# A change to a kernel

A Trainium2 kernel in raw Bass. Each change is traced through the code before it is run; then its result is given, and at the end why.

## The inputs

From the reference program:

~~~python
D_MODEL = 1024
BATCH = 1
SEQ = 256
DEPTH = 2
HEAD_DIM = 64
BLOCK = 128
A_Q_HEADS = 8
A_KV_HEADS = 2
A_GROUP = A_Q_HEADS // A_KV_HEADS
A_WINDOW = 128
B_HEADS = 8
C_HEADS = 16
C_PATTERNS = ((128, 1), (512, 4), (2048, 16))
MEM_LEN = 256
X_HEADS = 4
X_HEAD_DIM = D_MODEL // X_HEADS
D_FF = 2816
RMS_EPS = 1e-6
A_Q_W = A_Q_HEADS * HEAD_DIM
A_KV_W = A_KV_HEADS * HEAD_DIM
B_W = B_HEADS * HEAD_DIM
EVEN_IN = A_Q_W + 2 * A_KV_W + 3 * B_W
EVEN_MIX = A_Q_W + B_W
ODD_IN = 3 * C_HEADS * HEAD_DIM
ODD_MIX = C_HEADS * HEAD_DIM
EPS = 1e-6
A_HEADS = 8
A_DHEAD = 64
A_QK = A_HEADS * 2 * A_DHEAD
A_V = A_HEADS * 2 * A_DHEAD
Q_BLOCK = 128
M_HEADS = 8
M_DQK = 64
M_DV = 128
M_QK = M_HEADS * M_DQK
M_V = M_HEADS * M_DV
CONV_K = 4
CHUNK = 64
F_BIAS_OFFSET = 3.0
FFN_SCALE = 0.5
SPLIT_SIZES = [A_QK, A_QK, A_V, M_QK, M_QK, M_V, M_V, M_HEADS, M_HEADS, 2 * D_MODEL]
SPLIT_IDX = [int(v) for v in np.cumsum(SPLIT_SIZES)[:-1]]
C_IN = int(sum(SPLIT_SIZES))
def setup_inputs(seed=0):
    out = dict(first_inputs(seed))
    for name, value in second_inputs(seed + 1).items():
        if name != "x":
            out[name + "_2"] = value
    return out
def setup_inputs(seed=0):
    import zlib
    import numpy as np
    out = dict(_drawn_inputs(seed))
    spreads = {}
    factors = {'ffn1_norm': 2.839,
     'ev_q_gain': 8.0,
     'ev_k_gain': 8.0,
     'od_q_gain': 8.0,
     'od_k_gain': 8.0,
     'xa_norm': 8.0,
     'xa_mem_norm': 7.409,
     'xa_q_gain': 8.0,
     'xa_k_gain': 8.0,
     'ffn2_norm': 3.619,
     'attn_lam_q1_2': 34.71,
     'conv_b_2': 32.739,
     'igate_b_2': 200.0,
     'gate_b_2': 64.0,
     'ffn2_norm_post_2': 19.989,
     'ev_sinks': 8.0,
     'ffn1_norm_pre_2': 8.0,
     'ffn1_norm_post_2': 8.0,
     'mix_norm_pre_2': 5.994,
     'attn_lam_q2_2': 7.668,
     'attn_lam_k2_2': 8.0,
     'attn_norm_w_2': 8.0,
     'fgate_b_2': 4.374,
     'mlstm_norm_w_2': 8.0,
     'mix_norm_post_2': 8.0,
     'ffn2_norm_pre_2': 5.098}
    for name, (base, spread) in spreads.items():
        noise = np.random.default_rng([zlib.crc32(name.encode()), seed]).standard_normal(out[name].shape)
        drawn = base * np.exp(spread * noise) if base else spread * noise
        out[name] = __import__('jax').numpy.asarray(drawn.astype(out[name].dtype))
    for name, factor in factors.items():
        out[name] = (out[name] * factor).astype(out[name].dtype)
    return out
~~~

## The kernel

This version passes the check below. Parts that the changes do not touch are left out, as marked.

~~~python
import math
from contextlib import ExitStack
import numpy as np
import concourse.bass as bass
from concourse import mybir
F32 = mybir.dt.float32
F32R = mybir.dt.float32r
ALU = mybir.AluOpType
ACT = mybir.ActivationFunctionType
AX = mybir.AxisListType
P = 128
D = 1024
T = 256
C = D // P
DFF = 2816
FJ = DFF // P
HD = 64
# ... lines 18 to 20 left out
RING = 6
AHEAD = 4
# ... lines 23 to 30 left out
    at, n = {}, 0
# ... lines 32 to 41 left out
        at[name] = n
        n += k
    return at, n
VEC, NVEC = vec_columns()
def const_columns():
    at, n = {}, 0
    for name, k in (("ones", P), ("halves", 32), ("pairs", P), ("whole", P), ("ident", P), ("after", P), ("strict", 384), ("future", 384),
                    ("causal", 384)):
        at[name] = n
# ... lines 51 to 73 left out
    both = [np.ascontiguousarray(np.concatenate(b, 1).astype(np.float32)) for b in (biasa, biasc)]
# ... lines 75 to 86 left out
    def next(self, sem, k=1):
        self.count[sem] = self.count.get(sem, 0) + k
        return self.count[sem]
    def so_far(self, sem):
        return self.count.get(sem, 0)
def build(nc, stream_d, x_d, mem_d, vec_d, con_d, biasa_d, biasc_d, heads_d, out_d, stages=STAGES):
    total = sum(TILES[s] for s, _ in stages)
    with ExitStack() as ctx:
# ... lines 95 to 109 left out
        mem = v2[:, :, :].rearrange("p b n -> p (b n)").rearrange("p (c t) -> p c t", t=T)
# ... lines 111 to 114 left out
        rstd = {"x": sb("rstd_x", [P, T]), "m": sb("rstd_m", [P, T])}
# ... lines 116 to 136 left out
        bank = [ctx.enter_context(nc.psum_tensor(f"bank{i}", [P, 512], F32)) for i in range(8)]
        W_BANKS = (5, 7)
        STAT = 6
# ... lines 140 to 146 left out
        after = con[:, CON["after"]:CON["after"] + P]
# ... lines 148 to 155 left out
        hi_split, lo_split, tile_mm, acc_done = sem("hi_split"), sem("lo_split"), sem("tile_mm"), sem("acc_done")
# ... lines 157 to 159 left out
        x_ready, sq_made, sq_first, sq_second = sem("x_ready"), sem("sq_made"), sem("sq_first"), sem("sq_second")
        ss_ready, root_ready, rstd_ready = sem("ss_ready"), sem("root_ready"), sem("rstd_ready")
        norm_hi, norm_lo, mem_hi, mem_lo = sem("norm_hi"), sem("norm_lo"), sem("mem_hi"), sem("mem_lo")
        rcol_mm, rcol_ready = sem("rcol_mm"), sem("rcol_ready")
        w_evac, v_ready = sem("w_evac"), sem("v_ready")
        hsq, hss, hroot, hrecip, h_bc, qk_ready = (sem("hsq"), sem("hss"), sem("hroot"), sem("hrecip"), sem("h_bc"),
# ... lines 166 to 185 left out
        def groups_of(kind):
            if kind == "even":
                return [dict(maps=[([t], [4], slice(HD * m, HD * m + HD), t + 4 * m) for m in range(2)],
                             outs=[(m, HD * m, HD, HD * m, 0) for m in range(2)], dst=[t]) for t in range(4)]
            if kind == "odd":
                return [dict(maps=[([t], [8 + t], slice(HD * m, HD * m + HD), 2 * t + m) for m in range(2)],
                             outs=[(m, P * t + HD * m, HD, HD * m, 0) for m in range(2)], dst=[t]) for t in range(8)]
            if kind == "xa":
                return [dict(maps=[([8 + 2 * h, 9 + 2 * h], [2 * h, 2 * h + 1], slice(0, P), None)],
                             outs=[(0, T * h + P * m, P, 0, T * m) for m in range(2)], dst=[2 * h, 2 * h + 1])
                        for h in range(4)]
# ... lines 197 to 202 stand in the diff
                return causal
            first = bias_tile[kind]
            return z[:, first:first + (12 if kind == "even" else 24), :].rearrange("p a t -> p (a t)")[:, 384 * i:384 * i + 384]
        def spans(kind):
            return ((0, T), (T, 2 * T)) if kind == "xa" else ((0, P), (P, 3 * P))
        def diff_scale(layer):
            return 1.0 - (0.8 - 0.6 * math.exp(-0.3 * layer))
        def head_norm_of(name, i, layer):
            if name in ("evq", "odq"):
                return halves, False, [gain(name)] * 2, 1.0, 1
            if name in ("evk", "odk"):
# ... lines 214 to 221 left out
        def batch_of(name, i):
            return (0, True) if name in ("evk", "xaq", "xak") else (i % 2, i % 2 == 1)
        def rows_of(name):
            return 32 if name == "evk" else P
# ... lines 226 to 231 left out
        def before(kind, layer):
            def hs(name, i, a, b):
                return ("hs", name, i, layer, a, b)
            def hn(name, i, a, b):
                return ("hn", name, i, layer, a, b)
# ... lines 237 to 257 stand in the diff
            if kind == "xa":
                def q(i):
                    return ("xaq", i, 8 + 2 * i, 9 + 2 * i)
                def k(i):
# ... lines 262 to 271 stand in the diff
            if kind == "even":
                return [[("w", "a", "x", 5 + 2 * g), ("w", "a", "x", 6 + 2 * g)] for g in range(4)]
            if kind == "odd":
                out = [[("vh", "a", "x", v, (g + 1) // 2, (g + 1) % 2)] for g in range(7)] + [[]]
                out[0].append(("hn", "odk", 3, layer, 14, 15))
                out[1].insert(0, ("hb", "odk", layer, ((2, 12, 13), (3, 14, 15))))
                return out
            if kind == "xa":
                k3 = ("xak", 3, layer, 6, 7)
                return [[("hs", *k3), ("vh", "b", "m", v, 0, 1), ("hn", *k3)]] + [[("v", "b", "m", v, g)] for g in range(1, 4)]
# ... lines 282 to 312 left out
        def _(sp):
# ... lines 314 to 328 left out
            for c in range(C):
                sp.wait_ge(x_ready, x_updates - C + c + 1)
# ... lines 331 to 333 left out
        def _(pe):
            t = Tally()
            at = [0]
            turn = [0]
            last_read = [None, None]
            qk_of = {}
            evac_of = {}
            v_of = {}
            v_out = [None]
            tail_out = {}
            att = [None]
# ... lines 345 to 352 left out
            def w_tile(n, slot, out, hi, lo, ready=None):
# ... lines 354 to 361 left out
                return last.then_inc(tile_mm, 1)
            def pair_tile(n, slot, out, two, ready=None):
# ... lines 364 to 372 left out
                return mm(out, wh, both, False, True).then_inc(tile_mm, 1)
            def w_bank(read_by, count):
                k = turn[0] % 2
                turn[0] += 1
                if last_read[k]:
# ... lines 378 to 393 stand in the diff
                        slot = (n + i) % RING
                        wh, wl = w_hi[:, slot, c * P:(c + 1) * P], w_lo[:, slot, c * P:(c + 1) * P]
                        mm(outs[i][:, 0:T], wh, hi[:, c, :], c == 0, False)
                        mm(outs[i][:, 0:T], wh, lo[:, c, :], False, False)
                        last = mm(outs[i][:, 0:T], wl, hi[:, c, :], False, c == C - 1)
                        if c == C - 1:
                            last.then_inc(tile_mm, 1)
                at[0] += 3
            def w_next(buf, read_by, where=None):
                if where is None:
                    out = w_bank(read_by, 1)
                else:
                    out = bank[where]
                    t.next(read_by)
                w_tile(at[0], at[0] % RING, out[:, 0:T], *act_of[buf], fresh.pop(buf, None))
                at[0] += 1
            def v_half(buf, half):
# ... lines 411 to 425 left out
                last.then_inc(tile_mm, 1)
                at[0] += 1
            def sum_squares(stat=STAT):
                if t.next(root_ready) > 1:
                    pe.wait_ge(root_ready, t.so_far(root_ready) - 1)
                if t.so_far(sq_first) == 0:
                    pe.wait_ge(con_loaded, 32)
                pe.wait_ge(sq_first, t.next(sq_first))
                mm(bank[stat][:, 0:T], ones, sq[:, 0, :], True, False)
                pe.wait_ge(sq_second, t.next(sq_second))
                mm(bank[stat][:, 0:T], ones, sq[:, C // 2, :], False, True).then_inc(ss_ready, 1)
                t.next(rstd_ready)
                t.next(sq_made, C)
# ... lines 439 to 453 left out
            def ffn(k, after_mixer):
# ... lines 455 to 457 left out
                def first_three():
                    outs = [bank[i] for i in (*ffn_banks(0, after_mixer), ffn_banks(1, after_mixer)[0])]
                    for i in range(3):
                        wait_split(n0 + i)
                    for c in range(C):
                        ready(c)
                        both = a_of[0][:, c, :, :].rearrange("p a t -> p (a t)")
                        for i in range(3):
# ... lines 466 to 469 left out
                            if c == C - 1:
                                last.then_inc(tile_mm, 1)
# ... lines 472 to 475 left out
                def down(n, slot, jj, J, first=False, final=False):
# ... lines 477 to 486 left out
                    last.then_inc(tile_mm, 1)
# ... lines 488 to 491 left out
                pair_tile(n0 + 3, (s0 + 3) % RING, bank[ffn_banks(1, False)[1]][:, :], a_of[0])
                gate_up(n0 + 4, (s0 + 4) % RING, 0, base + 2)
                pe.wait_ge(root_ready, t.so_far(root_ready))
                down(n0 + 6, s0, 0, base, first=True)
                gate_up(n0 + 7, (s0 + 1) % RING, 1, base + 3)
                down(n0 + 9, (s0 + 3) % RING, 1, base + 1)
                with pe.Fori(0, (FJ - 4) // 2) as i:
                    for u in range(2):
                        n, slot, J = i * 6 + (n0 + 10 + 3 * u), (s0 + 10 + 3 * u) % RING, i * 2 + (base + 4 + u)
                        gate_up(n, slot, u, J)
                        down(n + 2, (slot + 2) % RING, u, J - 2)
                for j in (FJ - 2, FJ - 1):
                    n = n0 + FFN_TILES - FJ + j
                    down(n, n % RING, j % 2, base + j, final=j == FJ - 1)
                at[0] += FFN_TILES
                if k >= 4:
                    for c in range(C):
# ... lines 509 to 521 stand in the diff
                elif kind == "v":
                    for half in range(2):
                        v_half(u[0], half)
                    v_of[u[3]] = t.so_far(v_ready)
                elif kind == "vh":
# ... lines 527 to 532 stand in the diff
                    if t.so_far(rcol_ready):
                        pe.wait_ge(hroot, t.so_far(hroot))
                    for b in range(2):
                        last = mm(bank[STAT][:, b:b + 1], rstd[u[0]][0:1, b * P:(b + 1) * P], ones[0:1, 0:1], True, True)
                    last.then_inc(rcol_mm, 1)
                    t.next(rcol_ready)
                elif kind == "hn":
                    head_sums(*u)
                elif kind == "hb":
# ... lines 542 to 544 left out
            def head_sums(name, i, layer, a, b):
# ... lines 546 to 548 left out
                if pair == 0:
                    pe.wait_ge(rcol_ready, t.so_far(rcol_ready))
                    pe.wait_ge(root_ready, t.so_far(root_ready))
                    pe.wait_ge(hroot, t.so_far(hroot))
# ... lines 553 to 557 left out
                else:
                    tiles = range(1 if a == b else 2)
                    outs = [bank[STAT][64 * pair + 32 * e:64 * pair + 32 * e + 32, 0:T] for e in tiles]
# ... lines 561 to 572 left out
            def head_spread(name, layer, group):
# ... lines 574 to 577 left out
                outs = [bank[k] for k in spread_banks(name, group[-1][0]) if k is not None]
                if len(outs) == 1:
                    k = turn[0] % 2
                    turn[0] += 1
                    if last_read[k]:
                        pe.wait_ge(*last_read[k])
# ... lines 584 to 595 left out
            def attention(kind, layer):
# ... lines 597 to 603 left out
                def scores(g):
                    maps = groups[g]["maps"]
                    tiles = [i for qs, ks, _, _ in maps for i in qs + ks]
                    if kind == "mix":
                        pe.wait_ge(w_evac, max(evac_of[i] for i in tiles))
                    else:
                        pe.wait_ge(qk_ready, max(qk_of[i] for i in tiles))
# ... lines 611 to 620 left out
                def values(g):
# ... lines 622 to 624 left out
                    if g == 0:
                        pe.wait_ge(hroot, t.so_far(hroot))
# ... lines 627 to 629 left out
                    if kind in ("odd", "xa"):
                        pe.wait_ge(v_ready, v_of[g // 2 if kind == "odd" else g])
                    pe.wait_ge(pt_ready, base[pt_ready] + n_sets * (g + 1))
                    outs = groups[g]["outs"]
                    order = [(kb, o) for o in outs for kb in range(2)] if kind == "xa" else [(kb, o) for kb in range(2) for o in outs]
                    for kb, (m, vc, width, row, col) in order:
                        p = pt[:, (n_sets * g + m) % 2, :]
                        out = bank[O_BANK][row:row + width, col:col + T]
                        first = P if kb and blocks == 1 else 0
# ... lines 639 to 658 left out
                def outputs(tile, c0, c1):
                    hi, lo = act_of["a" if kind == "xa" else "b"]
                    pe.wait_ge(o_lo, base[o_lo] + (c1 - 1) // (C // len(groups)) + 1)
                    tail_part(tile, hi, lo, c0, c1)
# ... lines 663 to 665 left out
                for g in range(len(groups)):
                    for u in fill[g]:
                        unit(*u)
                    if kind == "odd" and g == 7:
                        outputs(0, 3, 5)
                        outputs(1, 0, 2)
# ... lines 672 to 676 left out
                    elif kind == "odd":
                        outputs(*((0, 0, 3) if g == 6 else (1, 2, 5)))
                    if n_sets == 2:
                        turn_over(g, 1)
                if kind == "mix":
# ... lines 682 to 689 stand in the diff
                if kind == "mix":
                    t.next(a_ready, len(groups))
                    t.next(o_out, len(groups))
# ... lines 693 to 695 left out
            def stick():
                pe.wait_ge(o_lo, t.so_far(o_lo))
                pe.wait_ge(w_evac, t.so_far(w_evac))
# ... lines 699 to 712 left out
                for h in range(8):
# ... lines 714 to 716 left out
                    col = slice(P + HD * h, P + HD * h + HD)
# ... lines 718 to 722 left out
            def lstm(layer):
                g, m, nm = sil[0:8, 0, :], sil[0:8, 1, :], hmid[0:8, 1, :]
                pe.wait_ge(g_rows, t.next(g_rows))
                pe.wait_ge(hroot, t.so_far(hroot))
# ... lines 727 to 764 left out
            def tail(buf, ready, read_by=x_ready):
                fresh[buf] = ready
                for _ in range(C):
# ... lines 768 to 774 stand in the diff
                for c in range(c0, c1):
                    wh, wl = w_hi[:, slot, c * P:(c + 1) * P], w_lo[:, slot, c * P:(c + 1) * P]
                    mm(out[:, 0:T], wh, hi[:, c, :], c == 0, False)
                    mm(out[:, 0:T], wh, lo[:, c, :], False, False)
                    last = mm(out[:, 0:T], wl, hi[:, c, :], False, c == C - 1)
                if c1 == C:
                    last.then_inc(tile_mm, 1)
            def mixer(kind, layer):
                fresh["a"] = each(norm_lo)
                if kind == "xa":
                    fresh["b"] = each(mem_lo)
                att[0] = attention(kind, layer)
                for u in before(kind, layer):
                    unit(*u)
                if kind == "even":
                    pe.wait_ge(v_ready, v_of[0])
                if kind in ("even", "odd"):
                    pe.wait_ge(qk_ready, t.so_far(qk_ready))
                pe.wait_ge(rcol_ready, t.so_far(rcol_ready))
                pe.wait_ge(w_evac, t.so_far(w_evac))
                for _ in att[0]:
                    pass
                if kind == "xa":
                    act_of["a"], act_of["b"] = act_of["b"], act_of["a"]
                    two_of["a"], two_of["b"] = two_of["b"], two_of["a"]
                if kind == "even":
                    stick()
                if kind == "even":
                    last_read[:] = [None, None]
                    tail("b", once(o_lo, t.so_far(o_lo)))
# ... lines 805 to 813 stand in the diff
                first_part = t.so_far(sp_lo)
                lstm(layer)
                fresh["b"] = pairs(first_part)
# ... lines 817 to 828 left out
                t.next(x_ready, C)
# ... lines 830 to 837 left out
        def _(act):
            t = Tally()
            high_of, low_of = {"a": a_hi, "b": b_hi}, {"a": a_lo, "b": b_lo}
            at = [0]
            done = [0]
            turn = [0]
            hs_count, batch_count = [0], [0]
            spread_of = []
            att = [None]
# ... lines 847 to 849 left out
            evac_of = {}
# ... lines 851 to 853 left out
            def split(m, raw_slot, slot, count_raw, used=True):
                act.wait_ge(raw_loaded[raw_slot], count_raw)
                if used:
                    act.wait_ge(tile_mm, m - (RING - 1))
# ... lines 858 to 863 left out
            def next_tile():
                split_to(at[0] + AHEAD + 1)
                at[0] += 1
            def root(out, factor, e, stat=STAT):
                act.wait_ge(ss_ready, t.next(ss_ready))
                nc.scalar.activation(out, bank[stat][:, 0:T], ACT.Sqrt, bias=eps[:, e:e + 1], scale=factor)\
                    .then_inc(root_ready, 1)
            def high(hi, source, name, c, signal):
                nc.scalar.activation(hi[:, c, :], source, ACT.Copy, scale=gain(name, c)).then_inc(signal, 1)
# ... lines 873 to 879 left out
            def x_high(name, c):
                act.wait_ge(x_ready, t.next(x_ready))
# ... lines 882 to 884 left out
            def ffn(k, following, after_mixer):
                base, n0 = k * FJ, at[0]
                def gate_rest_of(j, n):
                    act.wait_ge(tile_mm, n + 1)
                    nc.scalar.copy(pt[:, j % 2, 0:T], bank[ffn_banks(j, after_mixer)[0]][:, T:2 * T]).then_inc(gate_rest, 1)
                def up_rest_of(j, n):
                    act.wait_ge(tile_mm, n + 1)
# ... lines 892 to 898 left out
                def step(u, n, J, splits):
# ... lines 900 to 908 left out
                    act.wait_ge(tile_mm, n + 3)
# ... lines 910 to 924 left out
                first = n0 + 4 + AHEAD
# ... lines 926 to 943 left out
                if k >= 4:
                    for g in range(C // 2):
                        if g < 3:
                            act.wait_ge(acc_done, t.so_far(acc_done) - 2 + g)
                        else:
                            act.wait_ge(tile_mm, at[0])
                        for c in (2 * g, 2 * g + 1):
                            square(c, acc(c))
                    root(rt[:, 0, 0:T], 4.0 / D, 5)
# ... lines 953 to 961 stand in the diff
                elif kind == "trio":
                    next_tile()
                    next_tile()
                    root(rstd[u[1]][:, :], 1.0 / D, 0)
# ... lines 966 to 972 stand in the diff
                    if kind == "v":
                        next_tile()
                    elif u[4] == 0:
                        return
                    act.wait_ge(tile_mm, at[0])
                    act.wait_ge(rcol_ready, t.so_far(rcol_ready))
                    out = bank[W_BANKS[turn[0] % 2]]
                    for b in range(2):
                        nc.scalar.activation(dst[:, b, T * i:T * i + T], out[:, b * T:(b + 1) * T], ACT.Copy,
# ... lines 982 to 987 stand in the diff
                    t.next(rcol_ready)
                elif kind == "hs":
                    head_squares(*u)
                elif kind == "att":
                    next(att[0])
                elif kind == "hn":
                    head_root(*u)
                elif kind == "hb":
                    name, _, group = u
                    turn[0] += None in spread_banks(name, group[-1][0])
                    for _, a, b in group:
# ... lines 999 to 1001 left out
                elif kind == "split":
                    i = u[0]
                    act.wait_ge(qk_ready, qk_of[2 * i])
                    nc.scalar.copy(high_of["b"][:, 2 * i:2 * i + 2, :], z[:, 2 * i:2 * i + 2, :]).then_inc(sp_hi, 1)
                elif kind == "gated":
                    i = u[0]
                    act.wait_ge(ym_ready, t.next(ym_ready))
                    act.wait_ge(tile_mm, gates_end[0])
                    nc.scalar.copy(high_of["a"][:, 2 * i:2 * i + 2, :], z[:, 8 + 2 * i:10 + 2 * i, :]).then_inc(sp_hi, 1)
            def head_squares(name, i, layer, a, b):
# ... lines 1012 to 1019 left out
                else:
                    act.wait_ge(w_evac, max(evac_of[a], evac_of[b]))
# ... lines 1022 to 1027 left out
            def head_root(name, i, layer, a, b):
                _, wide, _, factor, e = head_norm_of(name, i, layer)
# ... lines 1030 to 1043 left out
                nc.scalar.activation(rt[0:rows, n % 2, 0:T], bank[STAT][0:rows, 0:T], ACT.Sqrt, bias=eps[0:rows, e:e + 1],
                                     scale=factor).then_inc(hroot, 1)
            def attention(kind, layer):
# ... lines 1047 to 1072 left out
                def turned(g, m):
# ... lines 1074 to 1077 left out
                    nc.scalar.copy(pt[:, ts % 2, 0:cols], bank[T_BANK][:, 0:cols]).then_inc(pt_ready, 1)
                def result(g):
# ... lines 1080 to 1085 left out
                    else:
                        nc.scalar.copy(high_of[into][:, dst[0]:dst[0] + n, :], src).then_inc(o_hi, 1)
# ... lines 1088 to 1109 left out
            def stick():
# ... lines 1111 to 1121 left out
                for g in range(4):
                    act.wait_ge(o_done, t.next(o_done))
                    nc.scalar.copy(high_of["b"][:, 4 + g, :], bank[g][:, 0:T]).then_inc(o_hi, 1)
# ... lines 1125 to 1130 left out
            def lstm(layer):
# ... lines 1132 to 1136 left out
                for h in range(8):
# ... lines 1138 to 1146 left out
                    if h == 6:
                        act.wait_ge(w_evac, evac_of[39])
# ... lines 1149 to 1157 left out
            def mixer(kind, layer, following):
# ... lines 1159 to 1161 left out
                att[0] = attention(kind, layer)
                for u in before(kind, layer):
                    unit(*u)
                    if kind == "mix" and u[0] == "w" and u[3] == 5:
                        gates()
# ... lines 1167 to 1173 stand in the diff
                if kind == "xa":
                    for parts in (high_of, low_of):
                        parts["a"], parts["b"] = parts["b"], parts["a"]
                if kind == "even":
                    stick()
                if kind != "mix":
                    for c in range(C):
                        next_tile()
                        if c == C // 2:
# ... lines 1183 to 1188 stand in the diff
                gates_end[0] = at[0]
                act.wait_ge(w_evac, t.so_far(w_evac))
                for k in range(C):
                    next_tile()
# ... lines 1193 to 1198 left out
                def part(k):
                    act.wait_ge(mrg_ready, t.next(mrg_ready))
                    nc.scalar.copy(high_of["b"][:, k, :], z[:, 16 + k, :]).then_inc(sp_hi, 1)
                for k in range(C):
                    next_tile()
# ... lines 1204 to 1206 left out
                for k in range(C):
                    next_tile()
                    out = bank[W_BANKS[(turn[0] + k) % 2]][:, 0:T]
                    act.wait_ge(tile_mm, at[0])
# ... lines 1211 to 1234 left out
        def _(dve):
            t = Tally()
            high_of, low_of = {"a": a_hi, "b": b_hi}, {"a": a_lo, "b": b_lo}
            at = [0]
            done = [0]
            turn = [0]
            batch_count = [0]
            att = [None]
# ... lines 1243 to 1254 left out
            def next_tile():
                split_to(at[0] + AHEAD + 1)
                at[0] += 1
            def factors(r, own=None):
                dve.wait_ge(root_ready, t.next(root_ready))
                if own:
                    nc.vector.reciprocal(r, r).then_inc(rstd_ready, 1)
                    dve.wait_ge(rstd_ready, t.next(rstd_ready))
                else:
                    chain(nc.vector.reciprocal(r, r))
            def low(hi, lo, source, name, c, made, signal):
                dve.wait_ge(made, t.next(made))
                nc.vector.scalar_tensor_tensor(lo[:, c, :], source, gain(name, c), hi[:, c, :].bitcast(F32),
                                               ALU.mult, ALU.subtract).then_inc(signal, 1)
# ... lines 1269 to 1282 left out
            def residual(c, source, factor):
                nc.vector.scalar_tensor_tensor(x[:, c, :], source, factor, x[:, c, :], ALU.mult, ALU.add)\
                    .then_inc(x_ready, 1)
            def post_norm(source, name, following):
# ... lines 1287 to 1289 left out
                def add(c):
                    dve.wait_ge(dve_step, base + c + 1)
                    nc.vector.tensor_tensor(x[:, c, :], temp[:, c, :], x[:, c, :], ALU.add).then_inc(x_ready, 1)
# ... lines 1293 to 1302 left out
            def ffn(k, following, after_mixer):
# ... lines 1304 to 1359 left out
                first = n0 + 4 + AHEAD
# ... lines 1361 to 1377 left out
                else:
                    for c in range(C):
                        if c < 6:
                            dve.wait_ge(acc_done, t.so_far(acc_done) + c // 2 + 1)
                        else:
                            dve.wait_ge(tile_mm, at[0])
                        residual(c, acc(c), 0.5)
                        x_low(following, c - 1)
                    x_low(following, C - 1)
# ... lines 1387 to 1409 stand in the diff
                    for i, tile in enumerate(tiles):
                        if i == 2:
                            next_tile()
# ... lines 1413 to 1419 stand in the diff
                    turn[0] += 1
# ... lines 1421 to 1426 stand in the diff
                    dve.wait_ge(rcol_mm, t.next(rcol_mm))
                    nc.vector.tensor_copy(rcol[u[0]][:, :], bank[STAT][:, 0:2]).then_inc(rcol_ready, 1)
                elif kind == "att":
                    next(att[0])
                elif kind == "hn":
                    head_reciprocal(*u)
                elif kind == "hb":
                    head_scale(*u)
                elif kind == "split":
                    i = u[0]
                    dve.wait_ge(sp_hi, t.next(sp_hi))
                    minus(low_of["b"][:, 2 * i:2 * i + 2, :], z[:, 2 * i:2 * i + 2, :], high_of["b"][:, 2 * i:2 * i + 2, :])\
# ... lines 1439 to 1444 left out
            def head_reciprocal(name, i, layer, a, b):
                if not batch_of(name, i)[1]:
                    return
                dve.wait_ge(hroot, t.next(hroot))
# ... lines 1449 to 1460 left out
            def head_scale(name, layer, group):
                outs = [bank[k] for k in spread_banks(name, group[-1][0]) if k is not None]
# ... lines 1463 to 1476 left out
            def attention(kind, layer):
# ... lines 1478 to 1531 left out
                if kind in ("even", "odd"):
                    dve.wait_ge(bias_loaded, 3 * 16 if kind == "even" else 9 * 16)
# ... lines 1534 to 1553 left out
            def stick():
# ... lines 1555 to 1578 left out
                for g in range(4):
                    dve.wait_ge(o_hi, t.next(o_hi))
                    minus(low_of["b"][:, 4 + g, :], bank[g][:, 0:T], high_of["b"][:, 4 + g, :]).then_inc(o_lo, 1)
            def gates(layer, step):
                xf, e, g, m = hmid[0:8, 0, :], hmid[0:8, 1, :], sil[0:8, 0, :], sil[0:8, 1, :]
                if step == 0:
                    dve.wait_ge(w_evac, t.so_far(w_evac))
# ... lines 1586 to 1599 left out
            def lambda_(layer):
                first = VEC[f"lam{layer}"]
# ... lines 1602 to 1650 left out
            def mixer(kind, layer, following):
                if kind == "mix":
                    lambda_(layer)
                att[0] = attention(kind, layer)
# ... lines 1655 to 1662 stand in the diff
                for _ in att[0]:
                    pass
                if kind == "xa":
                    for parts in (high_of, low_of):
                        parts["a"], parts["b"] = parts["b"], parts["a"]
                if kind == "even":
                    stick()
                if kind != "mix":
# ... lines 1671 to 1678 stand in the diff
                    return
                lstm(layer)
                base = t.so_far(gate_ready)
                t.next(gate_ready, 2 * C)
                for k in range(C):
                    next_tile()
                    dve.wait_ge(tile_mm, at[0])
                    dve.wait_ge(gate_ready, base + k + 1)
                    nc.vector.tensor_tensor(z[:, 16 + k, :], bank[W_BANKS[turn[0] % 2]][:, 0:T], z[:, 32 + k, :],
                                            ALU.mult).then_inc(mrg_ready, 1)
                    turn[0] += 1
                    for u in projection_between(k - 1, layer):
                        unit(*u)
                first = t.next(mrg_ready, 2 * C) - 2 * C
                def part(k):
                    dve.wait_ge(sp_hi, t.next(sp_hi))
                    minus(low_of["b"][:, k, :], z[:, 16 + k, :], high_of["b"][:, k, :]).then_inc(sp_lo, 1)
                for k in range(C):
                    next_tile()
                    dve.wait_ge(tile_mm, at[0])
# ... lines 1699 to 1702 left out
                    dve.wait_ge(mrg_ready, first + C)
# ... lines 1704 to 1736 left out
        def _(pool):
            t = Tally()
            high_of, low_of = {"a": a_hi, "b": b_hi}, {"a": a_lo, "b": b_lo}
            pool.dma_start(vec[:, 0:C], vec_d[:, 0:C]).then_inc(gain_loaded, 16)
            evac_of = {}
# ... lines 1742 to 1744 left out
            def add_squares():
                base = t.so_far(sq_made)
                t.next(sq_made, C)
                for c in range(1, C // 2):
                    pool.wait_ge(sq_made, base + c + 1)
                    ins = nc.gpsimd.tensor_tensor(sq[:, 0, :], sq[:, 0, :], sq[:, c, :], ALU.add)
                    if c < C // 2 - 1:
# ... lines 1752 to 1758 stand in the diff
                        evac_of[tile] = t.next(w_evac)
                elif kind == "mem":
                    add_squares()
                elif kind == "hn" and u[0] in ("xaq", "xak"):
                    t.next(qk_ready)
                elif kind == "hb":
                    for _, a, b in u[2]:
# ... lines 1766 to 1773 left out
            def conv(layer, c):
                pool.wait_ge(w_evac, evac_of[16 + c])
# ... lines 1776 to 1812 left out
            def bias_tiles(kind):
                first = bias_tile[kind]
                return z[:, first:first + (12 if kind == "even" else 24), :]
            def spread(n, pieces, out, source, size, signal):
                for i in range(pieces):
                    pool.wait_ge(tile_mm, n + 8 * i + 1)
# ... lines 1819 to 1828 left out
            for (stage, index), following in zip(stages, gains_after(stages)):
                if stage == "ffn" and index == 0:
                    spread(n0, 2, mem, mem_d, C // 2, mem_loaded)
                    spread(n0 + 16, 3, bias_tiles("even"), biasa_d.rearrange("p (a t) -> p a t", t=T), 4, bias_loaded)
                if stage == "ffn" and index == 1:
                    pool.wait_ge(x_ready, t.so_far(x_ready))
                    spread(n0, 6, bias_tiles("odd"), biasc_d.rearrange("p (a t) -> p a t", t=T), 4, bias_loaded)
# ... lines 1836 to 1872 left out
def pack(inputs):
# ... lines 1874 to 1960 left out
    x, mem = (a[k][0].T.reshape(C, P, T).transpose(1, 0, 2) for k in ("x", "mem"))
    arrays = dict(stream=stream, x=x, mem=mem, vec=vec, con=con, biasa=biasa, biasc=biasc, heads=heads)
    return {k: np.ascontiguousarray(u) for k, u in arrays.items()}
~~~

## The check

Each version is built for the chip and then run in the instruction-level simulator with its race detector on. The run must end, and the outputs must be finite and agree with the reference within bounds. A version can fail by a data race, a semaphore race, a deadlock, NaN or inf, wrong values, a read of memory that it has not written, or a refusal by the build. The simulator fills memory that was never written with NaN and refuses most reads of bytes that still belong to an earlier tile. The race detector takes semaphore waits and drains, with what follows from them, as order. Queue order serves between TensorE's matmuls and transposes, except in the row-tile case below; on another engine it does not order a compute instruction's write after an earlier compute instruction's read, whatever the distance. It also counts as data races, when nothing orders them, two engines on one PSUM bank and 32-partition quadrant, reads included; two matmuls from different row tiles of one tiling mode into one bank and quadrant; and two Pool instructions in which different Q7 cores both read or both write the same 16 partitions, the cores being counted from each operand's start partition. A wait on an engine's compute instruction covers its earlier compute instructions. Most reads of SBUF or PSUM bytes last written under another tensor's name are refused, padding included.

## Change 1, to the kernel above

~~~diff
--- before.py
+++ after.py
@@ -197,6 +197,7 @@
             return [dict(maps=[([h], [8 + h], slice(HD * m, HD * m + HD), None) for m in range(2)],
                          outs=[(0, P * h, P, 0, 0)], dst=[h]) for h in range(8)]
         T_BANK, O_BANK = 4, 6
+        TAIL_BANK = 1
         bias_tile = {"even": 13, "odd": 16}
         def bias_of(kind, i):
             if kind == "mix":
@@ -237,21 +238,22 @@
             def w(k, *where):
                 return ("w", "a", "x", k, *where)
             def start(*tiles):
-                return ("trio", "a", "x", tiles)
+                return ("trio", "a", "x", tiles, (T_BANK, 0, 2) if kind == "xa" else None)
             def hb(name, *pairs):
                 return ("hb", name, layer, pairs)
             def vh(i, half):
                 return ("vh", "a" if kind == "odd" or kind == "even" else "b", "x" if kind in ("odd", "even") else "m", v, i, half)
             if kind == "even":
-                return [start(0, 1, 2), w(3, 0), w(4, 1), ("col", "x"), hs("evq", 0, 0, 1), hs("evq", 1, 2, 3),
-                        hn("evq", 0, 0, 1), vh(0, 0), hn("evq", 1, 2, 3), hs("evk", 0, 4, 4), vh(0, 1), hn("evk", 0, 4, 4),
-                        vh(1, 0), hb("evq", (0, 0, 1), (1, 2, 3)), vh(1, 1), hb("evk", (0, 4, 4)), vh(2, 0), ("att",), vh(2, 1)]
+                return [start(0, 1, 2), w(3, 0), hs("evq", 0, 0, 1), w(4, 1), ("col", "x"), hn("evq", 0, 0, 1),
+                        hs("evq", 1, 2, 3), vh(0, 0), hn("evq", 1, 2, 3), hs("evk", 0, 4, 4), vh(0, 1), hn("evk", 0, 4, 4),
+                        ("mem",), vh(1, 0), hb("evq", (0, 0, 1), (1, 2, 3)), vh(1, 1), hb("evk", (0, 4, 4)), ("stat", "m"),
+                        vh(2, 0), ("col", "m"), ("att",), vh(2, 1)]
             if kind == "odd":
                 def q(i):
                     return ("odq", i, 2 * i, 2 * i + 1)
                 def k(i):
                     return ("odk", i, 2 * i + 8, 2 * i + 9)
-                return [start(0, 1, 2), w(3, 0), w(8, 1), ("col", "x"), hs(*q(0)), w(9), hs(*q(1)), hn(*q(0)), w(10),
+                return [start(0, 1, 2), w(3, 0), hs(*q(0)), w(8, 1), ("col", "x"), w(9), hs(*q(1)), hn(*q(0)), w(10),
                         hn(*q(1)), w(11), hs(*k(0)), hb("odq", q(0)[1:], q(1)[1:]), w(4), hs(*k(1)), hn(*k(0)), w(5),
                         hn(*k(1)), w(6), hs(*q(2)), hb("odk", k(0)[1:], k(1)[1:]), w(7), w(12), ("att",), hs(*q(3)), hn(*q(2)), w(13),
                         hn(*q(3)), w(14), hs(*k(2)), hb("odq", q(2)[1:], q(3)[1:]), w(15), vh(0, 0), hs(*k(3)), hn(*k(2))]
@@ -262,10 +264,9 @@
                     return ("xak", i, 2 * i, 2 * i + 1)
                 def wk(i):
                     return ("w", "b", "m", i)
-                return [("first", "a", "x", 8), w(9), ("mem",), w(10), hs(*q(0)), w(11), ("stat", "m"), w(12), hs(*q(1)),
-                        hn(*q(0)), w(13), ("col", "m"), w(14), hs(*q(2)), hn(*q(1)), w(15), wk(0), hs(*q(3)), hn(*q(2)),
-                        wk(1), wk(2), hs(*k(0)), hn(*q(3)), wk(3), wk(4), hs(*k(1)), hn(*k(0)), wk(5), wk(6), hs(*k(2)),
-                        hn(*k(1)), ("att",), wk(7), vh(0, 0), hn(*k(2))]
+                return [start(8, 9, 10), w(11, 1), hs(*q(0)), w(12, 3), ("mh", 0, layer), w(13), hn(*q(0)), ("mh", 2, layer), hs(*q(1)),
+                        w(14), ("mh", 4, layer), hn(*q(1)), w(15), ("mh", 6, layer), hs(*q(2)), wk(0), hn(*q(2)), hs(*q(3)), wk(1), wk(2), hn(*q(3)), hs(*k(0)), wk(3), wk(4),
+                        hn(*k(0)), hs(*k(1)), wk(5), wk(6), hs(*k(2)), hn(*k(1)), ("att",), wk(7), vh(0, 0), hn(*k(2))]
             return ([start(0, 1, 48), w(2, 0), w(3, 1), ("col", "x")]
                     + [w(k) for k in range(4, 12)] + [("att",)] + [w(k) for k in range(12, 16)] + [("v", "a", "x", v, i) for i in range(4)])
         def between(kind, layer):
@@ -378,16 +379,17 @@
                     pe.wait_ge(*last_read[k])
                 last_read[k] = (read_by, t.next(read_by, count))
                 return bank[W_BANKS[k]]
-            def three(buf, tiles):
+            def three(buf, tiles, where):
                 k, n = turn[0] % 2, at[0]
-                turn[0] += 2
-                outs = [bank[W_BANKS[k]], bank[W_BANKS[1 - k]], bank[T_BANK]]
+                outs = [bank[i] for i in where or (W_BANKS[k], W_BANKS[1 - k], T_BANK)]
                 hi, lo = act_of[buf]
                 ready = fresh.pop(buf)
                 for i in range(3):
                     wait_split(n + i)
                     evac_of[tiles[i]] = t.next(w_evac)
-                last_read[k], last_read[1 - k] = (w_evac, evac_of[tiles[0]]), (w_evac, evac_of[tiles[1]])
+                if where is None:
+                    turn[0] += 2
+                    last_read[k], last_read[1 - k] = (w_evac, evac_of[tiles[0]]), (w_evac, evac_of[tiles[1]])
                 for c in range(C):
                     ready(c)
                     for i in range(3):
@@ -509,13 +511,11 @@
                         sum_chunk(c)
                 t.next(x_ready, C)
             def unit(kind, *u):
-                if kind in ("first", "w"):
+                if kind == "w":
                     w_next(u[0], w_evac, *u[3:])
                     evac_of[u[2]] = t.so_far(w_evac)
-                    if kind == "first":
-                        sum_squares()
                 elif kind == "trio":
-                    three(u[0], u[2])
+                    three(u[0], u[2], u[3])
                     sum_squares()
                 elif kind == "att":
                     next(att[0])
@@ -527,6 +527,7 @@
                     v_half(u[0], u[4])
                     v_of[u[3]] = t.so_far(v_ready)
                 elif kind == "stat":
+                    pe.wait_ge(hroot, t.so_far(hroot))
                     sum_squares()
                 elif kind == "col":
                     pe.wait_ge(rstd_ready, t.so_far(rstd_ready))
@@ -682,8 +683,13 @@
                     unit(*lstm_between(0, layer)[0])
                 elif kind != "even":
                     for tile in range(2):
-                        outputs(tile, 5 if kind == "odd" else 0, 6)
+                        outputs(tile, 5 if kind == "odd" else 0, 6 if kind == "odd" else 4)
+                    if kind == "xa":
+                        for tile in range(2):
+                            outputs(tile, 4, 6)
                 values(last_group)
+                if kind in ("odd", "xa"):
+                    outputs(2, 0, 6)
                 t.next(max_done, nm * len(groups))
                 t.next(exp_done, nm * len(groups))
                 t.next(pt_ready, n_sets * len(groups))
@@ -768,7 +774,8 @@
                     w_next(buf, read_by)
             def tail_part(tile, hi, lo, c0, c1):
                 if c0 == 0:
-                    tail_out[tile] = (w_bank(x_ready, 1), at[0] % RING)
+                    tail_out[tile] = (w_bank(x_ready, 1) if tile < 2 else bank[TAIL_BANK], at[0] % RING)
+                    t.next(x_ready, int(tile >= 2))
                     wait_split(at[0])
                     at[0] += 1
                 out, slot = tail_out[tile]
@@ -805,9 +812,9 @@
                     return
                 if kind != "mix":
                     pe.wait_ge(o_lo, t.so_far(o_lo))
-                    for tile in range(2):
+                    for tile in range(3):
                         tail_part(tile, *act_of["b"], 6, C)
-                    for _ in range(C - 2):
+                    for _ in range(C - 3):
                         w_next("b", x_ready)
                     return
                 pe.wait_ge(v_ready, t.so_far(v_ready))
@@ -953,9 +960,7 @@
                 for c in range(C):
                     x_high(following, c)
             def unit(kind, *u):
-                if kind in ("first", "w"):
-                    if kind == "first":
-                        root(rstd[u[1]][:, :], 1.0 / D, 0)
+                if kind == "w":
                     next_tile()
                     evac_of[u[2]] = t.next(w_evac)
                     turn[0] += len(u) == 3
@@ -966,7 +971,7 @@
                     next_tile()
                     for tile in u[2]:
                         evac_of[tile] = t.next(w_evac)
-                    turn[0] += 2
+                    turn[0] += 0 if u[3] else 2
                 elif kind in ("v", "vh"):
                     _, norm, dst, i = u[:4]
                     next_tile()
@@ -982,6 +987,9 @@
                                              scale=rcol[norm][:, b:b + 1]).then_inc(v_ready, 1)
                     t.next(v_ready, 2)
                     turn[0] += 1
+                elif kind == "mh":
+                    for c in (u[0], u[0] + 1):
+                        high(high_of["b"], mem[:, c, :], f"mem{u[1]}", c, mem_hi)
                 elif kind == "stat":
                     root(rstd[u[0]][:, :], 1.0 / D, 0)
                 elif kind == "col":
@@ -1167,7 +1175,6 @@
                     if u[0] == "mem":
                         act.wait_ge(mem_loaded, 32)
                         for c in range(C):
-                            high(high_of["b"], mem[:, c, :], f"mem{layer}", c, mem_hi)
                             square(c, mem[:, c, :])
                 for _ in att[0]:
                     pass
@@ -1183,6 +1190,7 @@
                             warm(ACT.Sqrt)
                         if c:
                             x_high(following, c - 1)
+                    turn[0] += C if kind == "even" else C - 1
                     x_high(following, C - 1)
                     return
                 lstm(layer)
@@ -1387,23 +1395,18 @@
                 t.next(acc_done, 3)
                 t.next(x_ready, C)
             def unit(kind, *u):
-                if kind in ("first", "w"):
+                if kind == "w":
                     norm, tile = u[1:3]
                     out = bank[u[3] if len(u) > 3 else W_BANKS[turn[0] % 2]]
-                    if kind == "first":
-                        factors(rstd[norm][:, :], True)
-                    else:
-                        next_tile()
-                    dve.wait_ge(tile_mm, at[0] + (kind == "first"))
+                    dve.wait_ge(tile_mm, at[0] + 1)
                     nc.vector.tensor_tensor(z[:, tile, :], out[:, 0:T], rstd[norm][:, :], ALU.mult).then_inc(w_evac, 1)
-                    if kind == "first":
-                        next_tile()
+                    next_tile()
                     t.next(w_evac)
                     turn[0] += len(u) == 3
                 elif kind == "trio":
-                    _, norm, tiles = u
+                    _, norm, tiles, where = u
                     n, k = at[0], turn[0] % 2
-                    outs = [bank[W_BANKS[k]], bank[W_BANKS[1 - k]], bank[T_BANK]]
+                    outs = [bank[i] for i in where or (W_BANKS[k], W_BANKS[1 - k], T_BANK)]
                     next_tile()
                     factors(rstd[norm][:, :], True)
                     dve.wait_ge(tile_mm, n + 3)
@@ -1413,7 +1416,7 @@
                         nc.vector.tensor_tensor(z[:, tile, :], outs[i][:, 0:T], rstd[norm][:, :], ALU.mult).then_inc(w_evac, 1)
                     next_tile()
                     t.next(w_evac, 3)
-                    turn[0] += 2
+                    turn[0] += 0 if where else 2
                 elif kind == "v":
                     next_tile()
                     next_tile()
@@ -1421,6 +1424,9 @@
                 elif kind == "vh":
                     next_tile()
                     turn[0] += u[4]
+                elif kind == "mh":
+                    for c in (u[0], u[0] + 1):
+                        low(high_of["b"], low_of["b"], mem[:, c, :], f"mem{u[1]}", c, mem_hi, mem_lo)
                 elif kind == "stat":
                     factors(rstd[u[0]][:, :], True)
                 elif kind == "col":
@@ -1655,8 +1661,6 @@
                 for u in before(kind, layer):
                     unit(*u)
                     if u[0] == "mem":
-                        for c in range(C):
-                            low(high_of["b"], low_of["b"], mem[:, c, :], f"mem{layer}", c, mem_hi, mem_lo)
                         add_squares()
                     if kind == "mix" and u[0] == "w" and u[3] in (4, 8, 10):
                         gates(layer, (4, 8, 10).index(u[3]))
@@ -1671,8 +1675,9 @@
                     for c in range(C):
                         next_tile()
                         dve.wait_ge(tile_mm, at[0])
-                        residual(c, bank[W_BANKS[turn[0] % 2]][:, 0:T], 1.0)
-                        turn[0] += 1
+                        own = kind != "even" and c == 2
+                        residual(c, bank[TAIL_BANK if own else W_BANKS[turn[0] % 2]][:, 0:T], 1.0)
+                        turn[0] += not own
                         x_low(following, c - 1)
                     x_low(following, C - 1)
                     t.next(x_ready, C)
@@ -1752,7 +1757,7 @@
                         chain(ins)
                 ins.then_inc(sq_first, 1)
             def unit(kind, *u):
-                if kind in ("first", "w"):
+                if kind == "w":
                     evac_of[u[2]] = t.next(w_evac)
                 elif kind == "trio":
                     for tile in u[2]:
~~~

### Trace

1. Hunks in order.
 - `TAIL_BANK = 1` added.
 - `start` carries banks `(4, 0, 2)` for xa. Even gains `("mem",)`, `("stat","m")` and `("col","m")`; `hs` moves earlier in even and odd. Xa uses `start(8,9,10)`, `w(11,1)`, `w(12,3)` and four `mh` units.
 - PE: `three` takes `where`; `first` is gone; `stat` waits on hroot.
 - PE: xa outputs split at 4, and output tile 2 starts after `values(last_group)` in bank 1; `tail_part` and the mixer tail now count 3+5 tiles.
 - ACT: `first` gone, `mh` added, mem highs removed, turn += 8 or 7.
 - DVE: `w` evacuates before `next_tile`; `trio`, `mh` and the tail's `own` bank change.
 - Pool: `first` gone.

2. Mem statistics in even: who writes and reads sq? ACT's earlier `root` in the trio waited ss_ready, so PE's x-read of sq and the adders' work are complete before `square(c, mem...)`. ACT waits mem_loaded 32 first. Pool and DVE both run `add_squares` at `mem`, and PE takes sq_first and sq_second at `stat`. The mem sum is consumed at `stat`, long before the following x squares. The inner lines of `square` are left out.

3. STAT is bank 6. Can `stat m` overwrite head sums still being read? PE waits `hroot` to `so_far`; the last batch, evk, was read by ACT's Sqrt that increments hroot. `col m` then waits rstd_ready, which follows ACT's root read. DVE copies bank 6 columns 0:2 and increments rcol_ready. O_BANK is also 6, but PE waits `rcol_ready` after `before` and before draining the attention generator. The only part earlier is the single `("att",)`; `values` also waits pt_ready. What precedes its first yield is left out, but the same arrangement already stands in xa after its `col`.

4. Are rstd_m and rcol_m alive in xa? `rstd` has its own tensor for m. Memory normalisation sums do not depend on the layer, while the gain `mem{layer}` is applied in `mh`, so a second xa may reuse them. No printed line rewrites either; mem lives in v2 and both the old and new xa read it.

5. `mh` order: ACT highs c=0,1 into b_hi, then 2,3, then 4,5, then 6,7; DVE lows wait one mem_hi each and increment mem_lo. PE's `fresh["b"] = each(mem_lo)` is first used at wk(0), after all four units on both engines. Eight increments per xa match eight waits. Could b_hi still be read by the previous tail? ACT's last `x_high` waited x_ready for c=7, whose residual waited tile_mm of the last tail tile. WAR closed. PE and Pool show no branch and need none for `mh`.

6. Xa opening banks. After odd, bank 1 is read by residual c=2, and 5/7 by the others. The trio writes 4, 0, 2; those banks are disjoint from 1, 5, 7. Bank 4's last read is ACT's pt copy, covered by PE's pt_ready wait; score banks 0 and 2 were read before those. After even, `o_lo` covers stick's banks 0–3. `w(11,1)` follows the trio's ready(7), and residual 2 precedes x_low(7) on DVE, so bank 1 is free. Bank 3 likewise. Xa's first scores wait qk_ready for q0 and k0, whose DVE work comes after evacuations of 8..12.

7. DVE `w`: with at=n it waits tile_mm n+1, then `next_tile`. Could this starve PE of tile n? The previous next_tile ran `split_to(n-1+5)`, so tiles through about n+3 are split. Splitting tile n+4 needs slot n-2 free, already true. No cycle. The trio: next_tile, wait n+3, and further next_tiles, as in even.

8. Head orders in xa: hs q0 needs 8,9; q1 needs 10,11; q2 needs 12,13; q3 needs 14,15 after w(15). k0 needs 0,1 after wk(1); k1 needs 2,3 after wk(4); k2 needs 4,5 after wk(6). hn order remains q0..q3,k0..k2, with k3 in between. Each hs precedes its hn, and at most two are outstanding.

9. Turns. Xa trio adds 0 on PE, DVE and ACT. Tail on PE: tiles 0,1 take w_bank, tile 2 bank 1, then five w_next: 7 turns. DVE: c=0,1 turn, c=2 own, c=3..7: 7, with c=3 at turn+2 on both. ACT adds 7 (8 in even). Parities agree. x_ready on PE: 1+1+1+5 = 8.

10. Tail tile 2. Let the tail begin at N. The last earlier next_tile split through N+3, so wait_split(N+2) is met before any tail tile finishes; splitting N+3 needs tile_mm N-2. Completions come in order N, N+1, N+2 from `tail_part(...,6,C)`. o_lo for chunks 0..5: odd 5//1+1=6, xa 5//2+1=3; both exclude the last group, so PE does not wait on its own values. Xa's first part waits 3//2+1=2. K chunks 0..5 then 6,7 are each added once with the start flag only at c=0.

11. In odd, bank 1 was a score bank. Is a DVE or ACT read pending at `outputs(2, 0, 6)`? `values(last_group)` waited pt_ready for the last group; those pt copies follow the exps, which follow the maxima. Closed.

12. After xa comes ffn, where `first_three` writes once its three tiles are split and ready(0) is met; residual c=2 reads bank 1. Whether `ffn_banks(·, True)` includes bank 1 is in a left-out line. The Trainium skill's PSUM page makes a same bank and quadrant overlap of two engines an error; nothing printed puts bank 1 among the first three.

13. Weighing: counts, turns, splits and waits all balance. The riskiest new access is bank 1's tail accumulation; its entry is closed by the pt_ready wait in `values`, and in xa's opening by the bank list `(T_BANK, 0, 2)`. The ffn bank list remains unseen. The forecast is that the version passes.

Verdict before the run: it passes the check (chance of passing: 77 in 100).

### Result

The version passed the check. It also gave the right result on a Trainium2 chip.

## Why change 1 passed

A near version failed with a data race:

~~~text
PsumBankConflict: PSUM bank conflict (core 0): Activation READ(bank7) and the earlier PE WRITE(bank7) both use PSUM bank 7, partitions 0-31, and nothing orders them: the earlier instruction is PE instruction #6023 and engine Activation is only synchronized with PE instructions through #6014.
Prior Instruction I-4222 :  PE Matmult out=[dt.float32@bank7_set:[[512, 128], [1, 256]]] in=[dt.float32r@a_set+256:[[4096, 128], [1, 256]], dt.float32r@w_hi_set+5120:[[6144, 128], [1, 128]]] start_tensor_calc=False stop_tensor_calc=False tile_size=(128, 128) tile_position=(0, 0) 
[cut]
~~~

From that version to this one:

~~~diff
--- before.py
+++ after.py
@@ -1191,4 +1191,5 @@
                         if c:
                             x_high(following, c - 1)
+                    turn[0] += C if kind == "even" else C - 1
                     x_high(following, C - 1)
                     return
~~~

The easiest place to break is the bank alternation. All three engines pick `W_BANKS[turn[0] % 2]` from private counters. Before the change every projection tail took 8 alternating turns, an even number, so Activation could skip counting them. Now tail tile 2 of odd and xa sits in `bank[TAIL_BANK]`: PE's `w_bank(x_ready, 1) if tile < 2` and DVE's `turn[0] += not own` give 7 turns. Activation reads its counter in the `v`/`vh` evacuation, `out = bank[W_BANKS[turn[0] % 2]]`, and stays in step only through `turn[0] += C if kind == "even" else C - 1`.

The near version differs only by lacking that line. After such a tail, Activation's parity is opposite, and its next evacuation takes the other bank. Its `tile_mm` wait covers the intended tile, but not PE's newer write in the bank it reads. The message shows this: Activation reads bank7, PE #6023 wrote bank7, and Activation is synchronized only through #6014. The reading instruction is not named in the shown text; a value evacuation of a following mixer is likely.

The parity rule comes from the code. The bank conflict comes from the message, and the Trainium skill's PSUM page makes such an overlap a hardware error.

The trace in hindsight. Step 9 decided it: it counts 7 turns on PE and DVE and has Activation add 7, or 8 in even, which recounts correctly. It does not say what a missing count would break. Step 2 notes that the lines of `square` are left out. Step 11's chain from pt copies to exps to maxima rests on left-out attention lines, and step 12 leaves open the bank list of `ffn_banks`. The clean run settles step 12's doubt for the checked schedule: no bank 1 conflict was reported between the residual for `c == 2` and `first_three`. Step 13 names bank 1's accumulation as the riskiest access, while the near version's run shows Activation's turn count as the one that fails.

To carry over. When a change takes one tile out of a two-bank rotation, recount the turns on every engine that keeps its own counter, including an engine that could skip the count while the total was even, and follow the parity to its next bank read.
